# mLSTM inter-chunk term for the middle chunks: paired split-precision state matmuls with a per-row scale, masking in place, and reshuffled tiles and deferred work

A Trainium2 kernel in Tile, reviewed for correctness before it was run.

## The reference

~~~python
import jax, jax.numpy as jnp
from jax import lax
import numpy as np
D_MODEL = 1024
BATCH = 1
SEQ = 512
DEPTH = 1
F32 = jnp.float32
EPS = 1e-6
MEM_LEN = 256
GRID_W = 64
CONV_W = 3
ML_HEADS = 4
ML_HEAD_DIM = 128
ML_WIDTH = ML_HEADS * ML_HEAD_DIM
ML_CHUNK = 64
NA_HEADS = 8
NA_HEAD_DIM = 64
NA_WIDTH = NA_HEADS * NA_HEAD_DIM
NA_WIN_ROWS_MAX = 8
NA_WIN_COLS = 16
XA_HEADS = 4
XA_HEAD_DIM = 128
XA_WIDTH = XA_HEADS * XA_HEAD_DIM
N_BRANCHES = 3
D_FF = 2816
IN_SPLITS = (ML_WIDTH, ML_WIDTH, ML_WIDTH, ML_WIDTH, 4 * ML_HEADS, 3 * NA_WIDTH, XA_WIDTH, N_BRANCHES * D_MODEL)
IN_WIDTH = sum(IN_SPLITS)
NEG_INIT = -1e30
kernel_name = "hybrid_mlstm_natten_memxattn_block"
def rms_norm(x, g):
    xf = x.astype(F32)
    y = xf * lax.rsqrt(jnp.mean(xf * xf, axis=-1, keepdims=True) + EPS)
    return (y * g.astype(F32)).astype(x.dtype)
def dwconv3(x, w, b):
    xp = jnp.pad(x, ((0, 0), (1, 1), (0, 0)))
    return xp[:, :-2] * w[0] + xp[:, 1:-1] * w[1] + xp[:, 2:] * w[2] + b
def mlstm_chunkwise(q, k, v, i_pre, f_pre):
    B, H, S, Dh = q.shape
    L = ML_CHUNK
    NC = S // L
    q = q.astype(F32).reshape(B, H, NC, L, Dh) * (Dh ** -0.5)
    k = k.astype(F32).reshape(B, H, NC, L, Dh)
    v = v.astype(F32).reshape(B, H, NC, L, Dh)
    log_f = jax.nn.log_sigmoid(f_pre.astype(F32)).reshape(B, H, NC, L)
    log_i = i_pre.astype(F32).reshape(B, H, NC, L)
    a = jnp.cumsum(log_f, axis=-1)
    g = a[..., -1]
    w_end = g[..., None] - a + log_i
    m_end = jnp.max(w_end, axis=-1)
    def step(carry, xs):
        C, n, m = carry
        k_c, v_c, w_c, mw_c, g_c = xs
        m_new = jnp.maximum(g_c + m, mw_c)
        decay = jnp.exp(g_c + m - m_new)
        wt = jnp.exp(w_c - m_new[..., None])
        C_new = decay[..., None, None] * C + jnp.einsum('bhl,bhld,bhle->bhde', wt, v_c, k_c)
        n_new = decay[..., None] * n + jnp.einsum('bhl,bhle->bhe', wt, k_c)
        return (C_new, n_new, m_new), (C, n, m)
    init = (jnp.zeros((B, H, Dh, Dh), F32), jnp.zeros((B, H, Dh), F32), jnp.full((B, H), NEG_INIT, F32))
    xs = (jnp.moveaxis(k, 2, 0), jnp.moveaxis(v, 2, 0), jnp.moveaxis(w_end, 2, 0),
          jnp.moveaxis(m_end, 2, 0), jnp.moveaxis(g, 2, 0))
    _, (C_prev, n_prev, m_prev) = lax.scan(step, init, xs)
    C_prev = jnp.moveaxis(C_prev, 0, 2)
    n_prev = jnp.moveaxis(n_prev, 0, 2)
    m_prev = jnp.moveaxis(m_prev, 0, 2)
    causal = jnp.tril(jnp.ones((L, L), dtype=bool))
    D = a[..., :, None] - a[..., None, :] + log_i[..., None, :]
    D = jnp.where(causal, D, -jnp.inf)
    inter_log = a + m_prev[..., None]
    m_j = jnp.maximum(inter_log, jnp.max(D, axis=-1))
    qk = jnp.einsum('bhcjd,bhcsd->bhcjs', q, k)
    P = jnp.exp(D - m_j[..., None]) * qk
    inter_w = jnp.exp(inter_log - m_j)
    num = jnp.einsum('bhcjs,bhcsd->bhcjd', P, v) + inter_w[..., None] * jnp.einsum('bhcde,bhcje->bhcjd', C_prev, q)
    den = jnp.sum(P, axis=-1) + inter_w * jnp.einsum('bhce,bhcje->bhcj', n_prev, q)
    h = num / jnp.maximum(jnp.abs(den), jnp.exp(-m_j))[..., None]
    return h.reshape(B, H, S, Dh)
def mlstm_branch(q_pre, k_pre, v, o_pre, gates, w_conv, b_conv, b_ig, b_fg, norm_g):
    B, S, _ = q_pre.shape
    qk = jax.nn.silu(dwconv3(jnp.concatenate([q_pre, k_pre], axis=-1), w_conv, b_conv))
    q, k = jnp.split(qk, 2, axis=-1)
    heads = lambda t: t.reshape(B, S, ML_HEADS, ML_HEAD_DIM).transpose(0, 2, 1, 3)
    qh, kh, vh = heads(q), heads(k), heads(v)
    gt = gates.astype(F32).reshape(B, S, 4, ML_HEADS).transpose(2, 0, 3, 1)
    b_ig = b_ig.astype(F32)
    b_fg = b_fg.astype(F32)
    i_fw = gt[0] + b_ig[0][None, :, None]
    f_fw = gt[1] + b_fg[0][None, :, None]
    i_bw = gt[2] + b_ig[1][None, :, None]
    f_bw = gt[3] + b_fg[1][None, :, None]
    h_fw = mlstm_chunkwise(qh, kh, vh, i_fw, f_fw)
    flip = lambda t: jnp.flip(t, axis=2)
    h_bw = flip(mlstm_chunkwise(flip(qh), flip(kh), flip(vh), flip(i_bw), flip(f_bw)))
    h = h_fw + h_bw
    h = h * lax.rsqrt(jnp.mean(h * h, axis=-1, keepdims=True) + EPS)
    h = h * norm_g.astype(F32).reshape(ML_HEADS, 1, ML_HEAD_DIM)
    h = h.transpose(0, 2, 1, 3).reshape(B, S, ML_WIDTH)
    return (jax.nn.sigmoid(o_pre.astype(F32)) * h).astype(q_pre.dtype)
def neighbourhood_attention(q, k, v, rpb):
    B, S, _ = q.shape
    rows = S // GRID_W
    kr = min(NA_WIN_ROWS_MAX, rows)
    grid = lambda t: t.reshape(B, rows, GRID_W, NA_HEADS, NA_HEAD_DIM).transpose(0, 3, 1, 2, 4)
    qg, kg, vg = grid(q).astype(F32), grid(k), grid(v)
    r = jnp.arange(rows)
    row_start = jnp.clip(r - kr // 2, 0, rows - kr)
    row_idx = row_start[:, None] + jnp.arange(kr)[None, :]
    k_band = kg[:, :, row_idx].astype(F32)
    v_band = vg[:, :, row_idx].astype(F32)
    c = jnp.arange(GRID_W)
    col_start = jnp.clip(c - NA_WIN_COLS // 2, 0, GRID_W - NA_WIN_COLS)
    col_ok = (c[None, :] >= col_start[:, None]) & (c[None, :] < col_start[:, None] + NA_WIN_COLS)
    dr = row_idx - r[:, None] + (NA_WIN_ROWS_MAX - 1)
    dc = jnp.clip(c[None, :] - c[:, None] + (NA_WIN_COLS - 1), 0, 2 * NA_WIN_COLS - 2)
    bias = rpb.astype(F32)[:, dr[:, None, :, None], dc[None, :, None, :]]
    s = jnp.einsum('bhrcd,bhrkjd->bhrckj', qg, k_band) * (NA_HEAD_DIM ** -0.5) + bias[None]
    s = jnp.where(col_ok[None, None, None, :, None, :], s, -jnp.inf)
    p = jax.nn.softmax(s.reshape(B, NA_HEADS, rows, GRID_W, kr * GRID_W), axis=-1).reshape(s.shape)
    o = jnp.einsum('bhrckj,bhrkjd->bhrcd', p, v_band)
    return o.transpose(0, 2, 3, 1, 4).reshape(B, S, NA_WIDTH).astype(q.dtype)
def memory_cross_attention(q, mem_k, mem_v):
    B, S, _ = q.shape
    M = mem_k.shape[1]
    qh = q.reshape(B, S, XA_HEADS, XA_HEAD_DIM).astype(F32)
    kh = mem_k.reshape(B, M, XA_HEADS, XA_HEAD_DIM).astype(F32)
    vh = mem_v.reshape(B, M, XA_HEADS, XA_HEAD_DIM).astype(F32)
    s = jnp.einsum('bshd,bmhd->bhsm', qh, kh) * (XA_HEAD_DIM ** -0.5)
    p = jax.nn.softmax(s, axis=-1)
    o = jnp.einsum('bhsm,bmhd->bshd', p, vh)
    return o.reshape(B, S, XA_WIDTH).astype(q.dtype)
def conv_glu_ffn(h, w_up, w_conv, b_conv, w_down):
    a, u = jnp.split(h @ w_up, 2, axis=-1)
    return (jax.nn.gelu(dwconv3(a, w_conv, b_conv)) * u) @ w_down
def setup_inputs(seed: int = 0) -> dict:
    key = jax.random.key(seed)
    ks = jax.random.split(key, 24)
    def dense(k, shape, fan_in):
        return jax.random.normal(k, shape, F32) * (fan_in ** -0.5)
    def gain(k, shape):
        return 1.0 + 0.05 * jax.random.normal(k, shape, F32)
    def small(k, shape, scale):
        return scale * jax.random.normal(k, shape, F32)
    L = DEPTH
    return {
        "x": jax.random.normal(ks[0], (BATCH, SEQ, D_MODEL), F32),
        "mem": jax.random.normal(ks[1], (BATCH, MEM_LEN, D_MODEL), F32),
        "mix_norm_g": gain(ks[2], (L, D_MODEL)),
        "w_in": dense(ks[3], (L, D_MODEL, IN_WIDTH), D_MODEL),
        "b_ml_igate": small(ks[4], (L, 2, ML_HEADS), 0.1),
        "b_ml_fgate": jnp.linspace(3.0, 6.0, ML_HEADS, dtype=F32) + small(ks[5], (L, 2, ML_HEADS), 0.1),
        "w_ml_conv": dense(ks[6], (L, CONV_W, 2 * ML_WIDTH), CONV_W),
        "b_ml_conv": small(ks[7], (L, 2 * ML_WIDTH), 0.02),
        "ml_norm_g": gain(ks[8], (L, ML_WIDTH)),
        "na_rpb": small(ks[9], (L, NA_HEADS, 2 * NA_WIN_ROWS_MAX - 1, 2 * NA_WIN_COLS - 1), 0.1),
        "mem_norm_g": gain(ks[10], (L, D_MODEL)),
        "w_mem_kv": dense(ks[11], (L, D_MODEL, 2 * XA_WIDTH), D_MODEL),
        "b_merge_gate": small(ks[12], (L, N_BRANCHES * D_MODEL), 0.02),
        "w_br_ml": dense(ks[13], (L, ML_WIDTH, D_MODEL), ML_WIDTH),
        "w_br_na": dense(ks[14], (L, NA_WIDTH, D_MODEL), NA_WIDTH),
        "w_br_xa": dense(ks[15], (L, XA_WIDTH, D_MODEL), XA_WIDTH),
        "w_out": dense(ks[16], (L, D_MODEL, D_MODEL), D_MODEL),
        "ffn_norm_g": gain(ks[17], (L, D_MODEL)),
        "w_ffn_up": dense(ks[18], (L, D_MODEL, 2 * D_FF), D_MODEL),
        "w_ffn_conv": dense(ks[19], (L, CONV_W, D_FF), CONV_W),
        "b_ffn_conv": small(ks[20], (L, D_FF), 0.02),
        "w_ffn_down": dense(ks[21], (L, D_FF, D_MODEL), D_FF),
        "final_norm_g": gain(ks[22], (D_MODEL,)),
    }
def reference(x, mem, mix_norm_g, w_in, b_ml_igate, b_ml_fgate, w_ml_conv, b_ml_conv, ml_norm_g,
              na_rpb, mem_norm_g, w_mem_kv, b_merge_gate, w_br_ml, w_br_na, w_br_xa, w_out,
              ffn_norm_g, w_ffn_up, w_ffn_conv, b_ffn_conv, w_ffn_down, final_norm_g):
    split_points = [int(p) for p in np.cumsum(IN_SPLITS)[:-1]]
    for l in range(DEPTH):
        h = rms_norm(x, mix_norm_g[l])
        proj = h @ w_in[l]
        ml_q, ml_k, ml_v, ml_o, ml_gates, na_qkv, xa_q, merge_pre = jnp.split(proj, split_points, axis=-1)
        y_ml = mlstm_branch(ml_q, ml_k, ml_v, ml_o, ml_gates, w_ml_conv[l], b_ml_conv[l],
                            b_ml_igate[l], b_ml_fgate[l], ml_norm_g[l])
        na_q, na_k, na_v = jnp.split(na_qkv, 3, axis=-1)
        y_na = neighbourhood_attention(na_q, na_k, na_v, na_rpb[l])
        mem_k, mem_v = jnp.split(rms_norm(mem, mem_norm_g[l]) @ w_mem_kv[l], 2, axis=-1)
        y_xa = memory_cross_attention(xa_q, mem_k, mem_v)
        gates = jax.nn.sigmoid((merge_pre + b_merge_gate[l]).astype(F32)).astype(x.dtype)
        g_ml, g_na, g_xa = jnp.split(gates, N_BRANCHES, axis=-1)
        merged = g_ml * (y_ml @ w_br_ml[l]) + g_na * (y_na @ w_br_na[l]) + g_xa * (y_xa @ w_br_xa[l])
        x = x + merged @ w_out[l]
        x = x + conv_glu_ffn(rms_norm(x, ffn_norm_g[l]), w_ffn_up[l], w_ffn_conv[l], b_ffn_conv[l], w_ffn_down[l])
    return rms_norm(x, final_norm_g)
_drawn_inputs = setup_inputs
def setup_inputs(seed=0):
    import zlib
    import numpy as np
    out = dict(_drawn_inputs(seed))
    spreads = {}
    factors = {'b_ml_igate': 36.913,
     'b_ml_conv': 8.0,
     'ml_norm_g': 14.486,
     'na_rpb': 26.037,
     'mem_norm_g': 8.0,
     'b_merge_gate': 8.0,
     'b_ffn_conv': 16.286,
     'ffn_norm_g': 4.592}
    for name, (base, spread) in spreads.items():
        noise = np.random.default_rng([zlib.crc32(name.encode()), seed]).standard_normal(out[name].shape)
        drawn = base * np.exp(spread * noise) if base else spread * noise
        out[name] = __import__('jax').numpy.asarray(drawn.astype(out[name].dtype))
    for name, factor in factors.items():
        out[name] = (out[name] * factor).astype(out[name].dtype)
    return out
~~~

## The kernel before

This version passed the check below.

Parts that the change does not touch are left out, as marked.

~~~python
import math
from contextlib import ExitStack
import numpy as np
import concourse.bass as bass
import concourse.tile as tile
from concourse import mybir
from concourse.masks import make_identity
from concourse._compat import with_exitstack
F32 = mybir.dt.float32
F32R = mybir.dt.float32r
AF = mybir.ActivationFunctionType
ALU = mybir.AluOpType
AX = mybir.AxisListType
P = 128
S = 512
D = 1024
KT = D // P
NT = S // P
M = 256
DFF = 2816
FT = DFF // P
HF = FT // 2
LF = KT - 2
NU = 15
WARM = 14
RM, RB = 0.7, 1.25
RATE = 1.0
EPS = 1e-6
NEG = -1e30
BW = 1088
GAP = 16
HI256 = 48
HWD, HWT = 544, 576
UNIT = 2112
ROWS, GW = 8, 64
CW = (0, 8, 24, 32)
C_ML = (128.0 ** -0.5) / 4.0
XSC = 128.0 ** -0.5
GK = math.sqrt(2.0 / math.pi) * 0.044715
GC = 1.0 / 0.044715
TMC, TMK = (272, 512, 256), (4, 2, 4)
CUTS = ((0, 128, 256, 512, 1024), (0, 1024))
VEC = {}
# ... lines 44 to 48 left out
NVEC = _o
def block_list():
    L = []
# ... lines 52 to 79 left out
BLOCKS = block_list()
BINDEX = {}
# ... lines 82 to 85 left out
WTOTAL = _off
BCOLS = {n: (lambda k: P) for n in ("mlk", "o", "xaq", "memk", "naq", "nak", "g", "out", "ua", "uu", "dn")}
# ... lines 88 to 92 left out
def hybrid_block(ctx, tc, xg, xT, memT, wflat, vecs, gbias, nabias, outa, outb, outc):
    nc = tc.nc
    V, A, G, PE, SY = nc.vector, nc.scalar, nc.gpsimd, nc.tensor, nc.sync
    cp = ctx.enter_context(tc.tile_pool(name="cp", bufs=1))
    wp = ctx.enter_context(tc.tile_pool(name="wp", bufs=3))
    up = ctx.enter_context(tc.tile_pool(name="up", bufs=NU))
    sp = ctx.enter_context(tc.tile_pool(name="sp", bufs=7))
    tp = ctx.enter_context(tc.tile_pool(name="tp", bufs=2))
    mmp = ctx.enter_context(tc.tile_pool(name="mmp", bufs=4, space=bass.MemoryType.PSUM))
    atp = ctx.enter_context(tc.tile_pool(name="atp", bufs=4, space=bass.MemoryType.PSUM))
    dp = ctx.enter_context(tc.tile_pool(name="dp", bufs=1, space=bass.MemoryType.DRAM))
    uid = [0]
    def nm(s):
        uid[0] += 1
        return f"{s}_{uid[0]}"
    def unit(dt=F32):
        return up.tile([P, UNIT], dt, tag="unit", name=nm("u"))
    def scr(n=512):
        return sp.tile([P, S], F32, tag="scr", name=nm("s"))[:, :n]
    def tiny(n):
        return tp.tile([P, 32], F32, tag="tiny", name=nm("y"), bufs=12)[:, :n]
    def mmps():
        return mmp.tile([P, 512], F32, tag="mm", name=nm("mm"))
    def atps():
        return atp.tile([P, 512], F32, tag="at", name=nm("at"))
    raws, split = {}, {}
    RAW_AHEAD, SPLIT_AHEAD = 3, 1
    st = {"raw": 0, "split": 0}
    def emit_raw(i):
        key, n = BLOCKS[i]
        _, off, _ = BINDEX[key]
        r = wp.tile([P, BW], F32, tag="raw", name=nm("wr"), bufs=3)
# ... lines 125 to 141 left out
    def emit_split(i):
# ... lines 143 to 146 left out
        for a, b in hs:
# ... lines 148 to 150 left out
            else:
                h = wp.tile([P, HWT], F32R, tag="hi", name=nm("wh"), bufs=4)
                l = wp.tile([P, HWT], F32R, tag="lo", name=nm("wl"), bufs=4)
# ... lines 154 to 165 left out
    def weights(key):
# ... lines 167 to 173 left out
        return split.pop(i)
    def mm3(ps, lh, ll, rh, rl, start, stop):
        PE.matmul(ps, lh, rh, start=start, stop=False)
        PE.matmul(ps, lh, rl, start=False, stop=False)
        st["mm"] = PE.matmul(ps, ll, rh, start=False, stop=stop).ins
    def split_act(h, l, src, scale=1.0):
        A.activation(h, src, AF.Copy, scale=scale)
        V.scalar_tensor_tensor(l, src, scale, h.bitcast(F32), op0=ALU.mult, op1=ALU.subtract)
    vec = cp.tile([P, NVEC], F32, name="vec")
    gbf = cp.tile([P, 272], F32, name="gbf")
# ... lines 184 to 197 left out
    xgt = cp.tile([P, KT + S], F32, name="xgt")
# ... lines 199 to 218 left out
    cp.tile([P, GAP], F32, name="gap")
    ident = cp.tile([P, P], F32, name="ident")
    make_identity(nc, ident)
    ones = cp.tile([P, P], F32, name="ones")
    G.memset(ones, 1.0)
    onesr = cp.tile([P, P], F32R, name="onesr")
    G.memset(onesr.bitcast(F32), 1.0)
    nhalf = cp.tile([P, 16], F32, name="nhalf")
    G.memset(nhalf, -0.5)
    msk = []
    for d in range(2):
        sgn = 1 if d == 0 else -1
        m = cp.tile([P, P], F32, name=f"msk{d}")
# ... lines 232 to 236 left out
    for i in range(2):
        t = cp.tile([P, 514], F32, name=f"pad{i}")
# ... lines 239 to 241 left out
    mgbh = cp.tile([P, 24], F32, name="mgbh")
    V.tensor_scalar(mgbh, vec[:, VEC["mgb"]:VEC["mgb"] + 24], 0.5, None, op0=ALU.mult)
    ngh = cp.tile([P, 4], F32, name="ngh")
    V.tensor_scalar(ngh, vec[:, VEC["mlng"]:VEC["mlng"] + 4], 0.5, None, op0=ALU.mult)
    def two_parts(acc, ntok):
        h, l = [sp.tile([P, S], F32R, tag="scr", name=nm("s"))[:, :ntok] for _ in range(2)]
# ... lines 248 to 250 left out
    def folded(acc, ntok):
        lo, hi = slice(0, P // 2), slice(P // 2, P)
        t, parts = scr(ntok), sp.tile([P, S], F32R, tag="scr", name=nm("s"))[:, :ntok]
# ... lines 254 to 263 left out
    def rstd_cols(ps, ntok, tag, n=D):
# ... lines 265 to 269 left out
        col = cp.tile([P, nt], F32, name=f"rc_{tag}")
        st["pool"] = G.tensor_tensor(col, v, nhalf[:, :nt], op=ALU.pow).ins
        return col
    def rstd_wide(ps, ntok, tag, n=D):
        v, y = scr(ntok), scr(ntok)
        rb = cp.tile([P, ntok], F32, name=f"rb_{tag}", tag=f"rb{ntok}", bufs=1) if tag else scr(ntok)
# ... lines 276 to 282 left out
    XH = [hx[k // 4 * 2][:, (k % 4) * S:(k % 4 + 1) * S] for k in range(KT)]
    XL = [hx[k // 4 * 2 + 1][:, (k % 4) * S:(k % 4 + 1) * S] for k in range(KT)]
    acc = cp.tile([P, S], F32, name="acc_x", tag="acc", bufs=1)
# ... lines 286 to 317 left out
    late = []
    def flush():
        while late:
            late.pop(0)()
    def proj(key, XHs, XLs, n=S, at={}, ps=None):
        ws = weights(key)
        k0 = 0 if ps is None else 1
        if ps is None:
            ps = mmps()
        for k in range(k0, KT):
            mm3(ps[:, :n], ws[k][0], ws[k][1], XHs[k], XLs[k], k == 0, k == KT - 1)
            if k == 1:
                flush()
            if k in at:
                at[k]()
# ... lines 333 to 335 left out
    for k in range(KT):
        if k % 2 == 0:
            ws = weights(("mlq", k // 2))
        while done < min(KT, k + 1 + (k > 2)):
            x_part(done)
            done += 1
        wh, wl = ws[k % 2]
        if k == 1:
            for w, x in ((wh, XH), (wh, XL), (wl, XH)):
                for f in range(4):
                    PE.matmul(ps_q[f], w[:, f * P:(f + 1) * P], x[1], start=False, stop=False)
            continue
        for f in range(4):
            fs = slice(f * P, (f + 1) * P)
            if k == 0 and f == 0:
                hs = (slice(0, S // 2), slice(S // 2, S))
                for h in hs:
                    x_low(h)
                for i, (w, x, j) in enumerate(((wh, XH, 0), (wl, XH, 0), (wh, XH, 1), (wl, XH, 1), (wh, XL, 0), (wh, XL, 1))):
                    PE.matmul(ps_q[0][:, hs[j]], w[:, fs], x[0][:, hs[j]], start=i == 0, stop=False)
                continue
            mm3(ps_q[f], wh[:, fs], wl[:, fs], XH[k], XL[k], k == 0, k == KT - 1)
        if k == 0:
            ku = unit(F32R)
            kh, kl = ku[:, :2 * P], ku[:, S:S + 2 * P]
            split_act(kh, kl, wk)
            for f in range(2):
                fs = slice(f * P, (f + 1) * P)
                mm3(ps_k[f], kh[:, fs], kl[:, fs], XH[0], XL[0], True, False)
    xsum = folded(acc, S)
    def x_norm():
        ps = square_sums(xsum, S)
        norm.extend([rstd_wide(ps, S, "x"), rstd_cols(ps, S, "x")])
    proj(("mlk", 0), XH, XL, ps=ps_k[0], at={3: x_norm})
    proj(("mlk", 1), XH, XL, ps=ps_k[1])
    rb, rc = norm
    SY.dma_start(gbf, gbias.partition_broadcast(P))
    rcc = cp.tile([P, NT], F32, name="rcc")
    V.tensor_scalar(rcc, rc, C_ML, None, op0=ALU.mult)
    npad = [0]
    def conv(ps, rbt, w, b, i, n):
# ... lines 377 to 379 left out
        t1 = scr()
        A.activation(t1, pad[:, 0:512], AF.Identity, scale=vcol(w, i), bias=vcol(b, i))
        V.scalar_tensor_tensor(t1, pad[:, 1:513], vcol(w, n + i), t1, op0=ALU.mult, op1=ALU.add)
        V.scalar_tensor_tensor(t1, pad[:, 2:514], vcol(w, 2 * n + i), t1, op0=ALU.mult, op1=ALU.add)
        return t1
    def silu2(dst, sl, c):
        th = scr()
        A.activation(th, c, AF.Tanh, scale=0.5)
        V.scalar_tensor_tensor(dst[:, sl], th, 1.0, c, op0=ALU.add, op1=ALU.mult)
    qT, kT = unit(), unit()
    for f in range(4):
        silu2(qT, slice(f * S, (f + 1) * S), conv(ps_q[f], rb, "mlw", "mlb", f, 8))
    for f in range(4):
        ps = ps_k[f] if f < 2 else proj(("mlk", f), XH, XL)
        silu2(kT, slice(f * S, (f + 1) * S), conv(ps, rb, "mlw", "mlb", 4 + f, 8))
    mh_u, ml_u = unit(F32R), unit(F32R)
    MH = [mh_u[:, k * M:(k + 1) * M] for k in range(KT)]
    ML = [ml_u[:, k * M:(k + 1) * M] for k in range(KT)]
    macc = cp.tile([P, M], F32, name="acc_m")
    def mem_part(kp):
# ... lines 400 to 403 left out
        for i in range(2):
            k = 2 * kp + i
            split_act(MH[k], ML[k], t[:, i * M:(i + 1) * M], vcol("mem_g", k))
            if k == 0:
                V.scalar_tensor_tensor(macc, sq[:, :M], EPS * D / P, sq[:, M:2 * M], op0=ALU.add, op1=ALU.add)
            elif k > 1:
                V.tensor_tensor(macc, macc, sq[:, i * M:(i + 1) * M], op=ALU.add)
    Gt = cp.tile([P, NT, 16], F32, name="Gt")
# ... lines 412 to 414 left out
    nav_d = dp.tile([S, 1024], F32R, name="nav_d")
    for c in range(3):
        n, nk = TMC[c], TMK[c]
        pss = [(mmps if c % 2 else atps)() for _ in range(NT)]
        for h in range(KT // nk):
            ws = weights(("tm", c, h))
            for t in range(NT):
                tsl = slice(t * P, (t + 1) * P)
                for k in range(nk):
                    kk = nk * h + k
                    ps = pss[t][:, :n]
                    mm3(ps, XH[kk][:, tsl], XL[kk][:, tsl], ws[k][0], ws[k][1], kk == 0, kk == KT - 1)
        for t in range(NT):
            ps = pss[t]
            if c == 0:
                V.scalar_tensor_tensor(Gt[:, t, :], ps[:, :16], rc[:, t:t + 1], gb, op0=ALU.mult, op1=ALU.add)
            if c < 2:
                o = 16 if c == 0 else 0
                A.activation(va[:, t, 2 * c:2 * c + 2, 0:128],
                             ps[:, o:o + 256].rearrange("p (h c) -> p h c", h=2), AF.Copy, scale=rcc[:, t:t + 1])
            if c > 0:
                nv = sp.tile([P, S], F32R, tag="scr", name=nm("nv"))[:, :512]
                nvv = nv.rearrange("p (q y d) -> p q y d", q=2, y=4)
                pv = ps[:, n - 256:n].rearrange("p (q e d) -> p q e d", q=2, e=2)
                A.activation(nvv[:, :, 0:4:3, :], pv, AF.Copy, scale=rc[:, t:t + 1])
                for q in range(2):
                    V.scalar_tensor_tensor(nvv[:, q, 1:3, :], pv[:, q], rc[:, t:t + 1], nvv[:, q, 0:4:3, :].bitcast(F32),
                                           op0=ALU.mult, op1=ALU.subtract)
                G.dma_start(nav_d[t * P:(t + 1) * P, (c - 1) * 512:c * 512], nv)
    nav_v = nav_d.rearrange("(a r w) f -> a r w f", a=2, r=4)
    def load_vwin(hp):
# ... lines 446 to 452 left out
        return vw
    ml = {}
    def ml_prep():
        gv = Gt.rearrange("p t (d k h) -> p t d k h", d=2, k=2)
        T4 = lambda a: a.rearrange("p (t d h) -> p t d h", t=4, d=2)
        f = tiny(32)
        V.tensor_copy(T4(f), gv[:, :, :, 1, :])
        af = tiny(32)
        V.scalar_tensor_tensor(af, f, -1.0, f, op0=ALU.mult, op1=ALU.max)
        e = tiny(32)
        A.activation(e, af, AF.Exp, scale=-1.0)
        r = tiny(32)
        V.tensor_scalar(r, e, 2.0, None, op0=ALU.add)
        V.reciprocal(r, r)
        z = tiny(32)
# ... lines 468 to 470 left out
        p = tiny(32)
        V.tensor_scalar(p, z2, 1.0 / 15.0, None, op0=ALU.mult)
        for c in (13, 11, 9, 7, 5, 3):
            V.scalar_tensor_tensor(p, p, 1.0 / c, z2, op0=ALU.add, op1=ALU.mult)
        V.scalar_tensor_tensor(p, p, 1.0, z, op0=ALU.add, op1=ALU.mult)
        mn = tiny(32)
        V.tensor_scalar(mn, f, 0.0, None, op0=ALU.min)
        lf = cp.tile([P, 32], F32, name="lf")
        V.scalar_tensor_tensor(lf, p, -2.0, mn, op0=ALU.mult, op1=ALU.add)
        yield
        lfc = cp.tile([P, NT, 100], F32, name="lfc")
        with tc.issue_after(st["pool"]):
            G.memset(lfc, 0.0)
        for d in range(2):
            V.tensor_copy(lfc[:, :, 32 * d:32 * d + 4], T4(lf)[:, :, d, :])
            V.tensor_copy(lfc[:, :, 64 + 32 * d:68 + 32 * d], gv[:, :, d, 0, :])
        pl = atps()
        for t in range(NT):
            PE.transpose(pl[:100, t * P:(t + 1) * P], lfc[:, t, :], ident)
        lr = scr()
        A.activation(lr[:36], pl[:36, :], AF.Copy)
# ... lines 492 to 495 left out
        on = tp.tile([P, 2 * M], F32, tag="nab", name=nm("on"))
        with tc.issue_after(st["pool"]):
            G.memset(on[:36], 1.0)
        onv = on.rearrange("p (t c) -> p t c", t=NT)
        G.memset(onv[0:4, :, 0:1], 0.0)
        G.memset(onv[32:36, :, P - 1:P], 0.0)
        cu = tp.tile([P, 2 * M], F32, tag="nab", name=nm("cu"))
        with tc.issue_after(st["pool"]):
            G.memset(cu[:36], 0.0)
        V.tensor_tensor_scan(cu[0:4, :], on[0:4, :], lr[0:4, :], 0.0, op0=ALU.mult, op1=ALU.add)
# ... lines 506 to 509 left out
        rd = dp.tile([2, 4, S], F32, name="rd")
        yield
        V.tensor_tensor(rr[:36], cu[:36], mr[:36], op=ALU.subtract)
        for d in range(2):
            G.dma_start(rd[d], rr[32 * d:32 * d + 4, :])
        yield
        pm = atps()
        pmv = pm[:, :400].rearrange("p (t c) -> p t c", t=NT)
        for t in range(NT):
            PE.transpose(pmv[:, t, :], mr[:100, t * P:(t + 1) * P], ident[:100, :100])
        em = cp.tile([P, NT, 36], F32, name="em")
        cp.tile([P, NT, 38], F32, name="gap2")
        A.activation(lfc, pmv, AF.Copy)
        A.activation(em, pmv[:, :, 0:36], AF.Exp, scale=-1.0)
        def spread():
            ends = (lfc[:, :, 0:96].rearrange("p t (x c) -> p t x c", x=3)[:, :, 0:3:2, 0:4],
                    lfc[:, :, 4:100].rearrange("p t (x c) -> p t x c", x=3)[:, :, 0:3:2, 28:32])
            pt = atps()
            for d, e in ((0, P - 1), (1, 0)):
                PE.matmul(pt[:, 32 * d:32 * d + 32], ident[:, e:e + 1].to_broadcast([P, P]), ends[d],
                          start=True, stop=True)
            mt = cp.tile([P, 2, 4, 2, 4], F32, name="mt")
            V.tensor_copy(mt.rearrange("p d t x h -> p (d t x h)"), pt[:, :64])
            mh, tot = (mt[:, :, :, x, :].rearrange("p d t h -> p t d h") for x in range(2))
            V.tensor_tensor(tot, tot, mh, op=ALU.subtract)
            bi = cp.tile([P, 2, 4, 4], F32, name="bi")
            wt = cp.tile([P, 2, 4, 4], F32, name="wt")
            dec = cp.tile([P, 2, 2, 4], F32, name="dec")
            for d in range(2):
                V.tensor_tensor(bi[:, d], gv[:, :, d, 0, :], lfc[:, :, 64 + 32 * d:68 + 32 * d], op=ALU.subtract)
                V.tensor_tensor(wt[:, d], bi[:, d], tot[:, :, d, :], op=ALU.add)
                V.tensor_tensor(dec[:, d], tot[:, 1:3, d, :], mh[:, 2 * d:2 * d + 2, d, :], op=ALU.add)
            A.activation(wt, wt, AF.Exp)
            st["act"] = A.activation(dec, dec, AF.Exp).ins
            ml.update(bi=bi, mh=mh, wt=wt, dec=dec)
        ml.update(rd=rd, em=em)
        late.append(spread)
    def ml_all():
        yield from ml_prep()
        rd, em = ml["rd"], ml["em"]
        def load_R(h):
            R, rm = [], []
            for d in range(2):
                t = tp.tile([P, S], F32, tag="R", name=nm("R"), bufs=4)
                SY.dma_start(t, rd[d, h].partition_broadcast(P))
                R.append(t)
                rm.append(tp.tile([P, S], F32, tag="R", name=nm("R"), bufs=4))
            return R, rm
        def mask(R, rm):
            for d in range(2):
                with tc.issue_after(st["dve"]):
                    V.tensor_tensor(rm[d].rearrange("p (j c) -> p j c", j=4), R[d].rearrange("p (j c) -> p j c", j=4),
                                    msk[d].unsqueeze(1).to_broadcast([P, 4, P]), op=ALU.add)
        def keys(h):
            pt = atps()
            for J in range(NT):
                PE.transpose(pt[:, J * P:(J + 1) * P], kT[:, h * S + J * P:h * S + (J + 1) * P], ident)
            u = unit(F32R)
            wh, wl = [[u[:, o + 260 * j:o + 260 * j + 258] for j in range(2)] for o in (0, 520)]
            kh, kl = [u[:, o:o + 2 * P] for o in (1040, 1296)]
            ke = scr(2 * P)
            ew = tp.tile([P, S], F32, tag="H", name=nm("ew"), bufs=4)
            ew = [ew[:, o:o + 129] for o in (0, 132)]
            C = []
            A.activation(kh, pt[:, P:3 * P], AF.Copy)
            V.tensor_tensor(kl, pt[:, P:3 * P], kh.bitcast(F32), op=ALU.subtract)
            A.activation(ke.rearrange("p (j c) -> p j c", j=2), pt.rearrange("p (j c) -> p j c", j=4)[:, 0:4:3, :], AF.Copy)
            def weigh():
                wt = ml["wt"]
                for d in range(2):
                    V.tensor_scalar(ew[d], va[:, 3 * d, h, 0:129], wt[:, d, 3 * d, h:h + 1], None, op0=ALU.mult)
                    for j in range(2):
                        ds, col = slice(129 * d, 129 * d + 129), wt[:, d, j + 1, h:h + 1]
                        A.activation(wh[j][:, ds], va[:, j + 1, h, 0:129], AF.Copy, scale=col)
                        st["dve"] = V.scalar_tensor_tensor(wl[j][:, ds], va[:, j + 1, h, 0:129], col,
                                                           wh[j][:, ds].bitcast(F32), op0=ALU.mult,
                                                           op1=ALU.subtract).ins
            late.append(weigh)
            return (ke, kh, kl), (ew, wh, wl), C
        def states(h, k, w, C):
            flush()
            dec = ml["dec"]
            (ke, kh, kl), (ew, wh, wl) = k, w
            pc = [atps() for _ in range(2)]
            po = (0, 130, 0, 131)
            at = lambda J, d: pc[J // 2][:, po[J] + 129 * d:po[J] + 129 * d + 129]
            for J in range(NT):
                if J in (0, 3):
                    e = J // 3
                    PE.matmul(at(J, e), ke[:, e * P:(e + 1) * P], ew[e], start=True, stop=True)
                else:
                    o, js = po[J], slice((J - 1) * P, J * P)
                    mm3(pc[J // 2][:, o:o + 258], kh[:, js], kl[:, js], wh[J - 1], wl[J - 1], True, True)
            for d in range(2):
                t = tp.tile([P, 2 * M], F32, tag="nab", name=nm("C"))
                C.append([t[:, o:o + 129] for o in (0, 132, 264)])
            for d in range(2):
                last = None
                for i in range(3) if d == 0 else range(2, -1, -1):
                    if last is None:
                        A.activation(C[d][i], at(i + d, d), AF.Copy)
                    else:
                        V.scalar_tensor_tensor(C[d][i], C[d][last], dec[:, d, i + d - 1, h:h + 1], at(i + d, d),
                                               op0=ALU.mult, op1=ALU.add)
                    last = i
        def weights_J(h, J, R, rm):
            bi, mh = ml["bi"], ml["mh"]
            js, hs = slice(J * P, (J + 1) * P), slice(h * S + J * P, h * S + (J + 1) * P)
            ps = atps()
            kq = ps[:, 384:512]
            PE.matmul(kq, kT[:, hs], qT[:, hs], start=True, stop=True)
            E = tp.tile([P, 4, P], F32, tag="E", name=nm("E"))
            for d in range(2):
                with tc.issue_after(st["act"]):
                    A.activation(E[:, d, :], rm[d][:, js], AF.Exp, bias=bi[:, d, J, h:h + 1])
            ds = [d for d in range(2) if 0 <= J - 1 + 2 * d < NT]
            for d in ds:
                with tc.issue_after(st["act"]):
                    A.activation(E[:, 2 + d, :], R[d][:, js], AF.Exp, bias=mh[:, J - 1 + 2 * d, d, h:h + 1])
            V.tensor_tensor(E[:, 0:2, :], E[:, 0:2, :], kq.unsqueeze(1).to_broadcast([P, 2, P]), op=ALU.mult)
            a, b = 2 + ds[0], 3 + ds[-1]
            V.tensor_tensor(E[:, a:b, :], E[:, a:b, :], qT[:, hs].unsqueeze(1).to_broadcast([P, b - a, P]), op=ALU.mult)
            return E, ps
        def values_J(h, J, E, ps, C, H, ss):
            js = slice(J * P, (J + 1) * P)
            pv = ps[:, :260].rearrange("p (d c) -> p d c", d=2)
            for d in range(2):
                inter = 0 <= J - 1 + 2 * d < NT
                PE.matmul(pv[:, d, 0:129], E[:, d, :], va[:, J, h, 0:129], start=True, stop=not inter)
                if inter:
                    PE.matmul(pv[:, d, 0:129], E[:, 2 + d, :], C[d][J - 1 + d], start=False, stop=True)
            den = tiny(2)
            A.activation(den, pv[:, :, 128], AF.Abs)
            emv = em[:, J, :].rearrange("p (a b) -> p a b", b=4)
            V.tensor_tensor(den, den, emv[:, 0:9:8, h], op=ALU.max)
            V.reciprocal(den, den)
            A.activation(H[:, js], pv[:, 0, 0:128], AF.Copy, scale=den[:, 0:1])
            V.scalar_tensor_tensor(H[:, js], pv[:, 1, 0:128], den[:, 1:2], H[:, js], op0=ALU.mult, op1=ALU.add)
            sq = scr(128)
            A.activation(sq, H[:, js], AF.Square, accum_out=ss[:, J:J + 1])
        def normalise(H, ss):
            v = tiny(4)
            V.tensor_scalar(v, ss, 1.0 / 128.0, EPS, op0=ALU.mult, op1=ALU.add)
            rs = tiny(4)
            G.tensor_tensor(rs, v, nhalf[:, :4], op=ALU.pow)
            for J in range(NT):
                js = slice(J * P, (J + 1) * P)
                V.tensor_scalar(H[:, js], H[:, js], rs[:, J:J + 1], None, op0=ALU.mult)
        def emit_y(h, H):
            pt = atps()
            for J in range(NT):
                js = slice(J * P, (J + 1) * P)
                PE.transpose(pt[:, js], H[:, js], ident)
            y = scr()
            V.scalar_tensor_tensor(y, pt, ngh[:, h:h + 1], so[0][:, h * S:(h + 1) * S], op0=ALU.mult, op1=ALU.mult)
            hs = slice(h * S, (h + 1) * S)
            if not yml:
                yml.extend([unit(F32R), unit(F32R)])
            split_act(yml[0][:, hs], yml[1][:, hs], y)
        prev = None
        E = None
        R, rm = load_R(0)
        st_h = keys(0)
        yield
        for h in range(4):
            if prev:
                values_J(h - 1, 3, *E, C, *prev)
                normalise(*prev)
            states(h, *st_h)
            C = st_h[2]
            yield
            H = tp.tile([P, S], F32, tag="H", name=nm("H"), bufs=4)
            ss = tiny(4)
            mask(R, rm)
            E = weights_J(h, 0, R, rm)
            yield
            for J in range(1, NT):
                E2 = weights_J(h, J, R, rm)
                if J == 3 and h < 3:
                    R, rm = load_R(h + 1)
                    st_h = keys(h + 1)
                values_J(h, J - 1, *E, C, H, ss)
                E = E2
                if J == 1 and prev:
                    emit_y(h - 1, prev[0])
                yield
            prev = (H, ss)
        values_J(3, 3, *E, C, *prev)
        normalise(*prev)
        yield
        emit_y(3, prev[0])
        yield
    def na_all(nq, nk, vw0, yh, yl):
        QZ = [[tp.tile([P, S], F32R, tag="H", name=nm("QZ"), bufs=4) for _ in range(2)] for _ in range(2)]
        for pair in QZ:
            for e in range(2):
                G.memset(pair[e][64 - 64 * e:128 - 64 * e].bitcast(F32), 0.0)
        def prep(hp):
            qn = nq[:, hp * S:(hp + 1) * S]
            kn = nk[:, hp * S:(hp + 1) * S]
            QL = QZ[hp % 2]
            QS, KS = [], []
            for e in range(2):
                own, oth = slice(64 * e, 64 * e + 64), slice(64 - 64 * e, 128 - 64 * e)
                q2 = tp.tile([P, S], F32R, tag="R", name=nm("QS"), bufs=4)
                k2 = tp.tile([P, S], F32R, tag="R", name=nm("KS"), bufs=4)
                A.activation(q2[own], qn[own], AF.Copy)
                A.activation(k2[own], kn[own], AF.Copy)
                A.activation(q2[oth], qn[own], AF.Copy)
                V.tensor_tensor(k2[oth], kn[own], k2[own].bitcast(F32), op=ALU.subtract)
                V.tensor_tensor(QL[e][own], qn[own], q2[own].bitcast(F32), op=ALU.subtract)
                QS.append(q2)
                KS.append(k2.rearrange("p (r w) -> p r w", r=ROWS))
            return QS, KS, QL
        def bias_tile(i):
            bt = tp.tile([P, 2 * M], F32, tag="nab", name=nm("nab"))
            SY.dma_start(bt, nabias[i // 2, i % 2])
            return bt
        def scores(i, ops, bt):
            QS, KS, QL = ops
# ... lines 730 to 733 left out
            for j in range(2):
                b = 2 * bp + j
                bs = slice(b * P, (b + 1) * P)
                ks = KS[e][:, :, CW[b]:CW[b] + 32]
                PE.matmul(ps[:, j * M:(j + 1) * M], QS[e][:, bs], ks, start=True, stop=False)
                PE.matmul(ps[:, j * M:(j + 1) * M], QL[e][:, bs], ks, start=False, stop=True)
            smv = sm.rearrange("p (a b) -> p a b", a=2)
            for j in range(2):
                js = slice(j * M, (j + 1) * M)
                V.tensor_tensor_reduce(smv[:, j, :], ps[:, js], bt[:, js], 1.0, 2.0 * NEG, ALU.add, ALU.max,
                                       accum_out=mx[:, j:j + 1])
            V.tensor_scalar(mx, mx, -1.0, None, op0=ALU.mult)
            su = tiny(2)
            for j in range(2):
                A.activation(smv[:, j, :], smv[:, j, :], AF.Exp, bias=mx[:, j:j + 1], accum_out=su[:, j:j + 1])
            V.reciprocal(su, su)
            for j in range(2):
                A.activation(smv[:, j, :], smv[:, j, :], AF.Copy, scale=su[:, j:j + 1])
            return sm
        def transposes(i, sm):
            pt = atps()
            for j in range(4):
                PE.transpose(pt[:, j * P:(j + 1) * P], sm[:, j * P:(j + 1) * P], ident)
            pp = []
            for bl in range(2):
                w = tp.tile([P, 4, P], F32R, tag="E", name=nm("w")).rearrange("p a b -> p (a b)")
                wv = w[:, :512].rearrange("p (k x q) -> p k x q", k=2, x=2)
                src = pt[:, bl * 256:(bl + 1) * 256].rearrange("p (k q) -> p k q", k=2)
                A.activation(wv[:, :, 0, :], src, AF.Copy)
                V.tensor_tensor(wv[:, :, 1, :], src, wv[:, :, 0, :].bitcast(F32), op=ALU.subtract)
                pp.append(w)
            return pp
        def values(i, pp, vw):
            e, bp = (i // 2) % 2, i % 2
            py = atps()
            for bl in range(2):
                for hf in range(2):
                    c = (2 * (2 * bp + bl) + hf) * 256 + e * P
                    PE.matmul(py[:, bl * 256:(bl + 1) * 256], vw[:, c:c + P], pp[bl][:, hf * 256:(hf + 1) * 256],
                              start=hf == 0, stop=hf == 1)
            return py
        def store(i, py):
            h, bp = i // 2, i % 2
            e = h % 2
            hs, es, os = slice(h // 2 * S, (h // 2 + 1) * S), slice(64 * e, 64 * e + 64), slice(64 - 64 * e, 128 - 64 * e)
            pv = py.rearrange("p (b x q) -> p b x q", b=2, x=2)
            y = scr(256)
            yv = y.rearrange("p (b q) -> p b q", b=2)
            A.activation(yv[es], pv[os, :, 0, :], AF.Copy)
            V.tensor_tensor(yv[es], yv[es], pv[es, :, 1, :], op=ALU.add)
            V.tensor_tensor(yv[es], yv[es], pv[es, :, 0, :], op=ALU.add)
            bs = slice(2 * bp, 2 * bp + 2)
            y4 = y[es].rearrange("p (b r c) -> p b r c", b=2, r=ROWS)
            yhv = yh[es, hs].rearrange("p (r b c) -> p b r c", r=ROWS, b=4)[:, bs]
            ylv = yl[es, hs].rearrange("p (r b c) -> p b r c", r=ROWS, b=4)[:, bs]
            for b in range(2):
                A.activation(yhv[:, b], y4[:, b], AF.Copy)
                V.tensor_tensor(ylv[:, b], y4[:, b], yhv[:, b].bitcast(F32), op=ALU.subtract)
        n = 16
        ops = prep(0)
# ... lines 794 to 797 left out
        for t in range(n + 2):
            if t < n:
                nb = bias_tile(t + 1) if t + 1 < n else None
                sms[t] = scores(t, ops, bt)
                bt = nb
# ... lines 803 to 813 left out
    def xa_all(xq, mk, mv, yh, yl):
        rt = lambda: tp.tile([P, S], F32R, tag="R", name=nm("X"), bufs=4)
        vv = lambda a: a.rearrange("p (m c) -> p m c", m=2)
        def prep(h):
            q, k = (rt(), rt()), rt()
            split_act(q[0], q[1], xq[:, h * S:(h + 1) * S])
            k = (k[:, :M], k[:, M:])
            split_act(k[0], k[1], mk[:, h * M:(h + 1) * M])
            return q, k
        def prep_v(h):
            v = rt()
            v = (v[:, :M], v[:, M:])
            split_act(vv(v[0]), vv(v[1]), vv(mv)[:, :, h * P:(h + 1) * P])
            return v
        def scores(tq, q, k):
            ps = atps()
            for i in range(2):
                t = 2 * tq + i
                tsl = slice(t * P, (t + 1) * P)
                mm3(ps[:, i * M:(i + 1) * M], q[0][:, tsl], q[1][:, tsl], k[0], k[1], True, True)
            mx = tiny(2)
            psv = ps.rearrange("p (a b) -> p a b", a=2)
            V.tensor_reduce(mx, psv, axis=AX.X, op=ALU.max, negate=True)
            V.tensor_scalar(mx, mx, XSC, None, op0=ALU.mult)
            sm = scr()
            su = tiny(2)
            for i in range(2):
                A.activation(sm[:, i * M:(i + 1) * M], psv[:, i, :], AF.Exp, scale=XSC, bias=mx[:, i:i + 1],
                             accum_out=su[:, i:i + 1])
            V.reciprocal(su, su)
            for i in range(2):
                V.tensor_scalar(sm[:, i * M:(i + 1) * M], sm[:, i * M:(i + 1) * M], su[:, i:i + 1], None, op0=ALU.mult)
            return sm
        def transposes(tq, sm, pT):
            pt = atps()
            for i in range(2):
                for hf in range(2):
                    PE.transpose(pt[:, (2 * hf + i) * P:(2 * hf + i + 1) * P],
                                 sm[:, i * M + hf * P:i * M + (hf + 1) * P], ident)
            for hf in range(2):
                ms = slice(tq * M, (tq + 1) * M)
                split_act(pT[hf][0][:, ms], pT[hf][1][:, ms], pt[:, hf * M:(hf + 1) * M])
        def values(h, v, pT):
            py = atps()
            for hf in range(2):
                vs = slice(hf * P, (hf + 1) * P)
                mm3(py, v[0][:, vs], v[1][:, vs], pT[hf][0], pT[hf][1], hf == 0, hf == 1)
            hs = slice(h * S, (h + 1) * S)
            split_act(yh[:, hs], yl[:, hs], py)
        q, k = prep(0)
        yield
        prev = None
        for h in range(4):
            sm = [scores(tq, q, k) for tq in range(2)]
            if prev:
                values(h - 1, *prev)
            yield
            v = prep_v(h)
            pT = [[sp.tile([P, S], F32R, tag="scr", name=nm("s"))[:, :S] for _ in range(2)] for _ in range(2)]
            for tq in range(2):
                transposes(tq, sm[tq], pT)
            prev = (v, pT)
            if h < 3:
                q, k = prep(h + 1)
            yield
        values(3, *prev)
        yield
    gens = []
# ... lines 882 to 893 left out
    so = []
    gens.append(ml_all())
    xq = unit()
    for f in range(4):
# ... lines 898 to 901 left out
    for f in range(4):
        ps = proj(("o", f), XH, XL)
        t = scr()
        V.tensor_tensor(t, ps, rb, op=ALU.mult)
        A.activation(t, t, AF.Tanh, scale=0.5)
        if f == 0:
            so.append(unit())
            msum = folded(macc, M)
        if f == 1:
# ... lines 911 to 991 left out
    GH = [mhu[k // 4 * 2][:, (k % 4) * S:(k % 4 + 1) * S] for k in range(KT)]
    GL = [mhu[k // 4 * 2 + 1][:, (k % 4) * S:(k % 4 + 1) * S] for k in range(KT)]
# ... lines 994 to 998 left out
    HH = [h2[k // 4 * 2][:, (k % 4) * S:(k % 4 + 1) * S] for k in range(KT)]
    HL = [h2[k // 4 * 2 + 1][:, (k % 4) * S:(k % 4 + 1) * S] for k in range(KT)]
    acc2 = cp.tile([P, S], F32, name="acc_2", tag="acc", bufs=1)
# ... lines 1002 to 1013 left out
    acc3 = cp.tile([P, S], F32, name="acc_3", tag="acc", bufs=1)
# ... lines 1015 to 1125 left out
    for hh in range(2):
        gu = [unit(F32R) for _ in range(6)]
        UH = [gu[k // 4][:, (k % 4) * S:(k % 4 + 1) * S] for k in range(HF)]
        UL = [gu[3 + k // 4][:, (k % 4) * S:(k % 4 + 1) * S] for k in range(HF)]
# ... lines 1130 to 1261 left out
def kernel(**inputs):
# ... lines 1263 to 1267 left out
    args = {k: nc.dram_tensor(k, v.shape, mybir.dt.from_np(v.dtype), kind="ExternalInput").ap() for k, v in arrays.items()}
    oa = nc.dram_tensor("outa", (D, S // 2), F32, kind="ExternalOutput").ap()
    ob = nc.dram_tensor("outb", (P, D), F32, kind="ExternalOutput").ap()
    oc = nc.dram_tensor("outc", (P, D), F32, kind="ExternalOutput").ap()
# ... lines 1272 to 1279 left out
~~~

## The change

For the two middle chunks both directions have a carried state. The version therefore multiplies the raw split query once against a paired 258-column state in float32r, and applies the decay `exp(a - m + m_prev)` afterwards as a per-row scalar. The edge chunks keep their pre-weighted query, now in `eq`, so the separate masked copy `rm` goes away and the mask is added to `R` in place. That frees `R` slots, so the next head's rows can be loaded earlier. The split states reuse the `wh`/`wl` columns and the split query uses spare columns of the same unit; the final row scaling moves to ScalarE and is deferred.

~~~diff
--- before.py
+++ after.py
@@ -538,43 +538,57 @@
             for d in range(2):
                 V.tensor_tensor(bi[:, d], gv[:, :, d, 0, :], lfc[:, :, 64 + 32 * d:68 + 32 * d], op=ALU.subtract)
                 V.tensor_tensor(wt[:, d], bi[:, d], tot[:, :, d, :], op=ALU.add)
                 V.tensor_tensor(dec[:, d], tot[:, 1:3, d, :], mh[:, 2 * d:2 * d + 2, d, :], op=ALU.add)
+            for d in range(2):
+                sc = tot[:, 1:3, d, :]
+                V.tensor_tensor(sc, lfc[:, 1:3, 64 + 32 * d:68 + 32 * d], lfc[:, 1:3, 32 * d:32 * d + 4], op=ALU.subtract)
+                V.tensor_tensor(sc, sc, mh[:, 2 * d:2 * d + 2, d, :], op=ALU.add)
             A.activation(wt, wt, AF.Exp)
+            A.activation(tot[:, 1:3], tot[:, 1:3], AF.Exp)
             st["act"] = A.activation(dec, dec, AF.Exp).ins
-            ml.update(bi=bi, mh=mh, wt=wt, dec=dec)
+            ml.update(bi=bi, mh=mh, wt=wt, dec=dec, sc=tot)
         ml.update(rd=rd, em=em)
         late.append(spread)
     def ml_all():
         yield from ml_prep()
         rd, em = ml["rd"], ml["em"]
         def load_R(h):
-            R, rm = [], []
+            R = []
             for d in range(2):
                 t = tp.tile([P, S], F32, tag="R", name=nm("R"), bufs=4)
                 SY.dma_start(t, rd[d, h].partition_broadcast(P))
                 R.append(t)
-                rm.append(tp.tile([P, S], F32, tag="R", name=nm("R"), bufs=4))
-            return R, rm
-        def mask(R, rm):
+            return R
+        def edges(h, R, eq):
+            mh = ml["mh"]
+            for i in range(2):
+                J, d = 3 * i, 1 - i
+                A.activation(eq[:, i, :], R[d][:, J * P:(J + 1) * P], AF.Exp, bias=mh[:, J - 1 + 2 * d, d, h:h + 1])
+            qe = qT[:, h * S:(h + 1) * S].rearrange("p (j c) -> p j c", j=4)[:, 0:4:3, :]
+            V.tensor_tensor(eq, eq, qe, op=ALU.mult)
             for d in range(2):
-                with tc.issue_after(st["dve"]):
-                    V.tensor_tensor(rm[d].rearrange("p (j c) -> p j c", j=4), R[d].rearrange("p (j c) -> p j c", j=4),
-                                    msk[d].unsqueeze(1).to_broadcast([P, 4, P]), op=ALU.add)
-        def keys(h):
+                r4 = R[d].rearrange("p (j c) -> p j c", j=4)
+                V.tensor_tensor(r4, r4, msk[d].unsqueeze(1).to_broadcast([P, 4, P]), op=ALU.add)
+        def keys(h, R):
             pt = atps()
             for J in range(NT):
                 PE.transpose(pt[:, J * P:(J + 1) * P], kT[:, h * S + J * P:h * S + (J + 1) * P], ident)
             u = unit(F32R)
             wh, wl = [[u[:, o + 260 * j:o + 260 * j + 258] for j in range(2)] for o in (0, 520)]
             kh, kl = [u[:, o:o + 2 * P] for o in (1040, 1296)]
-            ke = scr(2 * P)
-            ew = tp.tile([P, S], F32, tag="H", name=nm("ew"), bufs=4)
-            ew = [ew[:, o:o + 129] for o in (0, 132)]
+            ke = scr()
+            ee = tp.tile([P, S], F32, tag="H", name=nm("ee"), bufs=4)
+            eq = ee[:, :2 * P].rearrange("p (i c) -> p i c", i=2)
+            ew = [t[:, 2 * P:2 * P + 129] for t in (ke, ee)]
+            q = [u[:, o:o + 2 * P] for o in (1552, 1808)]
             C = []
             A.activation(kh, pt[:, P:3 * P], AF.Copy)
             V.tensor_tensor(kl, pt[:, P:3 * P], kh.bitcast(F32), op=ALU.subtract)
-            A.activation(ke.rearrange("p (j c) -> p j c", j=2), pt.rearrange("p (j c) -> p j c", j=4)[:, 0:4:3, :], AF.Copy)
+            qs = qT[:, h * S + P:h * S + 3 * P]
+            A.activation(q[0], qs, AF.Copy)
+            V.tensor_tensor(q[1], qs, q[0].bitcast(F32), op=ALU.subtract)
+            A.activation(ke[:, :2 * P].rearrange("p (j c) -> p j c", j=2), pt.rearrange("p (j c) -> p j c", j=4)[:, 0:4:3, :], AF.Copy)
             def weigh():
                 wt = ml["wt"]
                 for d in range(2):
                     V.tensor_scalar(ew[d], va[:, 3 * d, h, 0:129], wt[:, d, 3 * d, h:h + 1], None, op0=ALU.mult)
@@ -584,10 +598,12 @@
                         st["dve"] = V.scalar_tensor_tensor(wl[j][:, ds], va[:, j + 1, h, 0:129], col,
                                                            wh[j][:, ds].bitcast(F32), op0=ALU.mult,
                                                            op1=ALU.subtract).ins
             late.append(weigh)
-            return (ke, kh, kl), (ew, wh, wl), C
-        def states(h, k, w, C):
+            if h > 0:
+                late.append(lambda: edges(h, R, eq))
+            return (ke, kh, kl), (ew, wh, wl), C, q, eq, R
+        def states(h, k, w, C, q, eq, R):
             flush()
             dec = ml["dec"]
             (ke, kh, kl), (ew, wh, wl) = k, w
             pc = [atps() for _ in range(2)]
@@ -599,11 +615,12 @@
                     PE.matmul(at(J, e), ke[:, e * P:(e + 1) * P], ew[e], start=True, stop=True)
                 else:
                     o, js = po[J], slice((J - 1) * P, J * P)
                     mm3(pc[J // 2][:, o:o + 258], kh[:, js], kl[:, js], wh[J - 1], wl[J - 1], True, True)
-            for d in range(2):
-                t = tp.tile([P, 2 * M], F32, tag="nab", name=nm("C"))
-                C.append([t[:, o:o + 129] for o in (0, 132, 264)])
+            tj = [tp.tile([P, 2 * M], F32, tag="nab", name=nm("C")) for _ in range(2)]
+            pair = lambda j, d: tj[j][:, 129 * d:129 * d + 129]
+            one = [t[:, 258:387] for t in tj]
+            C.extend([[pair(0, 0), pair(1, 0), one[0]], [one[1], pair(0, 1), pair(1, 1)]])
             for d in range(2):
                 last = None
                 for i in range(3) if d == 0 else range(2, -1, -1):
                     if last is None:
@@ -611,51 +628,64 @@
                     else:
                         V.scalar_tensor_tensor(C[d][i], C[d][last], dec[:, d, i + d - 1, h:h + 1], at(i + d, d),
                                                op0=ALU.mult, op1=ALU.add)
                     last = i
-        def weights_J(h, J, R, rm):
-            bi, mh = ml["bi"], ml["mh"]
+            for j in range(2):
+                split_act(wh[j], wl[j], tj[j][:, :258])
+        def weights_J(h, J, R):
+            bi = ml["bi"]
             js, hs = slice(J * P, (J + 1) * P), slice(h * S + J * P, h * S + (J + 1) * P)
             ps = atps()
             kq = ps[:, 384:512]
             PE.matmul(kq, kT[:, hs], qT[:, hs], start=True, stop=True)
-            E = tp.tile([P, 4, P], F32, tag="E", name=nm("E"))
+            E = tp.tile([P, 4, P], F32, tag="E", name=nm("E"))[:, 0:2, :]
             for d in range(2):
                 with tc.issue_after(st["act"]):
-                    A.activation(E[:, d, :], rm[d][:, js], AF.Exp, bias=bi[:, d, J, h:h + 1])
-            ds = [d for d in range(2) if 0 <= J - 1 + 2 * d < NT]
-            for d in ds:
-                with tc.issue_after(st["act"]):
-                    A.activation(E[:, 2 + d, :], R[d][:, js], AF.Exp, bias=mh[:, J - 1 + 2 * d, d, h:h + 1])
-            V.tensor_tensor(E[:, 0:2, :], E[:, 0:2, :], kq.unsqueeze(1).to_broadcast([P, 2, P]), op=ALU.mult)
-            a, b = 2 + ds[0], 3 + ds[-1]
-            V.tensor_tensor(E[:, a:b, :], E[:, a:b, :], qT[:, hs].unsqueeze(1).to_broadcast([P, b - a, P]), op=ALU.mult)
+                    A.activation(E[:, d, :], R[d][:, js], AF.Exp, bias=bi[:, d, J, h:h + 1])
+            V.tensor_tensor(E, E, kq.unsqueeze(1).to_broadcast([P, 2, P]), op=ALU.mult)
             return E, ps
-        def values_J(h, J, E, ps, C, H, ss):
+        def values_J(h, J, E, ps, k, w, C, q, eq, R, H, ss):
             js = slice(J * P, (J + 1) * P)
             pv = ps[:, :260].rearrange("p (d c) -> p d c", d=2)
             for d in range(2):
-                inter = 0 <= J - 1 + 2 * d < NT
+                inter = (J, d) in ((0, 1), (NT - 1, 0))
                 PE.matmul(pv[:, d, 0:129], E[:, d, :], va[:, J, h, 0:129], start=True, stop=not inter)
                 if inter:
-                    PE.matmul(pv[:, d, 0:129], E[:, 2 + d, :], C[d][J - 1 + d], start=False, stop=True)
+                    PE.matmul(pv[:, d, 0:129], eq[:, J // (NT - 1), :], C[d][J - 1 + d], start=False, stop=True)
             den = tiny(2)
-            A.activation(den, pv[:, :, 128], AF.Abs)
+            both = J in (1, 2)
+            if both:
+                pi = mmps()[:, :258]
+                qs = slice((J - 1) * P, J * P)
+                mm3(pi, q[0][:, qs], q[1][:, qs], w[1][J - 1], w[2][J - 1], True, True)
+                pi = pi.rearrange("p (d c) -> p d c", d=2)
+                sc = ml["sc"][:, J, :, h]
+                V.tensor_tensor(den, pi[:, :, 128], sc, op=ALU.mult)
+                V.tensor_tensor(den, den, pv[:, :, 128], op=ALU.add)
+                A.activation(den, den, AF.Abs)
+            else:
+                A.activation(den, pv[:, :, 128], AF.Abs)
             emv = em[:, J, :].rearrange("p (a b) -> p a b", b=4)
             V.tensor_tensor(den, den, emv[:, 0:9:8, h], op=ALU.max)
             V.reciprocal(den, den)
             A.activation(H[:, js], pv[:, 0, 0:128], AF.Copy, scale=den[:, 0:1])
             V.scalar_tensor_tensor(H[:, js], pv[:, 1, 0:128], den[:, 1:2], H[:, js], op0=ALU.mult, op1=ALU.add)
+            if both:
+                V.tensor_tensor(den, den, sc, op=ALU.mult)
+                for d in range(2):
+                    V.scalar_tensor_tensor(H[:, js], pi[:, d, 0:128], den[:, d:d + 1], H[:, js], op0=ALU.mult, op1=ALU.add)
             sq = scr(128)
             A.activation(sq, H[:, js], AF.Square, accum_out=ss[:, J:J + 1])
         def normalise(H, ss):
             v = tiny(4)
             V.tensor_scalar(v, ss, 1.0 / 128.0, EPS, op0=ALU.mult, op1=ALU.add)
             rs = tiny(4)
             G.tensor_tensor(rs, v, nhalf[:, :4], op=ALU.pow)
-            for J in range(NT):
-                js = slice(J * P, (J + 1) * P)
-                V.tensor_scalar(H[:, js], H[:, js], rs[:, J:J + 1], None, op0=ALU.mult)
+            def scale():
+                for J in range(NT):
+                    js = slice(J * P, (J + 1) * P)
+                    A.activation(H[:, js], H[:, js], AF.Copy, scale=rs[:, J:J + 1])
+            late.append(scale)
         def emit_y(h, H):
             pt = atps()
             for J in range(NT):
                 js = slice(J * P, (J + 1) * P)
@@ -667,36 +697,40 @@
                 yml.extend([unit(F32R), unit(F32R)])
             split_act(yml[0][:, hs], yml[1][:, hs], y)
         prev = None
         E = None
-        R, rm = load_R(0)
-        st_h = keys(0)
+        R = load_R(0)
+        st_h = keys(0, R)
         yield
         for h in range(4):
             if prev:
-                values_J(h - 1, 3, *E, C, *prev)
+                values_J(h - 1, 3, *E, *own, *prev)
                 normalise(*prev)
             states(h, *st_h)
-            C = st_h[2]
+            own = st_h
+            R = own[-1]
+            if h < 3:
+                R2 = load_R(h + 1)
             yield
             H = tp.tile([P, S], F32, tag="H", name=nm("H"), bufs=4)
             ss = tiny(4)
-            mask(R, rm)
-            E = weights_J(h, 0, R, rm)
+            if h == 0:
+                edges(0, R, own[-2])
+            E = weights_J(h, 0, R)
             yield
             for J in range(1, NT):
-                E2 = weights_J(h, J, R, rm)
+                E2 = weights_J(h, J, R)
                 if J == 3 and h < 3:
-                    R, rm = load_R(h + 1)
-                    st_h = keys(h + 1)
-                values_J(h, J - 1, *E, C, H, ss)
+                    st_h = keys(h + 1, R2)
+                values_J(h, J - 1, *E, *own, H, ss)
                 E = E2
                 if J == 1 and prev:
                     emit_y(h - 1, prev[0])
                 yield
             prev = (H, ss)
-        values_J(3, 3, *E, C, *prev)
+        values_J(3, 3, *E, *own, *prev)
         normalise(*prev)
+        flush()
         yield
         emit_y(3, prev[0])
         yield
     def na_all(nq, nk, vw0, yh, yl):
~~~

## The check

The check is the build for the chip, then a run in the instruction-level simulator with its race detector on. The run must end, and the outputs must be finite and agree with the reference within bounds. The ways it can end:

A. it passes
B. a data race: two accesses to the same memory (SBUF, PSUM or DRAM) that nothing orders, a PSUM bank conflict among them
C. a semaphore race: a wait that different increments can meet, or an increment or clear that is not ordered with a wait and can change what the wait sees
D. deadlock or hang: instructions wait on each other for ever, whether the build finds the cycle, the simulator stops, or the run times out
E. NaN or inf turns up in an output or on the way
F. wrong values: finite, but they differ from the reference by more than the check allows
G. a read of memory that was never written or still holds another tile's data, or an access out of bounds
H. the build refuses the kernel: no space, an operand or instruction that the hardware rules do not allow, or a check of the builder such as low-precision accumulation
I. the chip stops the program with an error

## The review, before the run

**Scale algebra.** `lfc[:, 1:3, 64+32d…]` holds the in-chunk sum a, and `lfc[:, 1:3, 32d…]` holds m. Adding `mh[:, 2 * d:2 * d + 2, d, :]` matches the old bias index J-1+2d for J=1,2 (2d and 2d+1). `tot` is overwritten only after the first loop has built `wt` and `dec` from it. The exponent is at most about 0, so no inf arises.

**State layout.** `tj[0]` holds C[0][0] at 0:129 and C[1][1] at 129:258, the two states J=1 needs. `tj[1]` holds C[0][1] and C[1][2] for J=2. The edges read C[1][0] (`one[1]`) and C[0][2] (`one[0]`) at 258:387, inside 512. The recurrence writes all 258 columns before `split_act(wh[j], wl[j], tj[j][:, :258])`. That write to `wh`/`wl` follows the state matmuls that read them, a tracked WAR.

**Numerator and denominator.** The denominator gains `pi[:, :, 128]*sc` before Abs and max. H gains `pi*(den*sc)` after the reciprocal, and `den` is rescaled only after both earlier uses in code order. Each new Vector instruction has at most one PSUM operand (`pi` or `pv`), so the one-PSUM-input rule in the Trainium skill's PSUM page holds.

**Edges and in-place mask.** `edges` reads R[1] at chunk 0 with mh index 1, and R[0] at chunk 3 with index 2; both match the old formula. The exponentials precede the in-place `r4` add. For h>0, `edges` is in `late`, and `states(h)` flushes before `weights_J(h, 0)`. For h=0 it is called directly, after the flush that ran `spread`. The lambda binds the arguments of `keys`, not loop variables.

**Unit columns.** `wh`/`wl` end at 1038, `kh`/`kl` span 1040–1552, and `q` spans 1552–2064, below 2112. `ke` and `ee` use 256+129=385 of 512 columns.

**Slots, tag by tag.**
- R (4): two per head, with two heads overlapping. `load_R(h+1)` needs slots whose last readers in `weights_J(h-1, 3)` are already emitted.
- H (4): at most `ee(h)`, `H(h)`, `ee(h+1)` or `H(h-1)`, `ee(h)`, `H(h)`, so three live.
- nab (2): `tj[0]` lives to `values_J(h, 3)`, emitted before `states(h+1)` writes the new pair.
- scr and tiny: lifetimes are essentially unchanged.
- No new persistent tile and no larger tag, so SBUF and PSUM space stay the same.

**PSUM.** `pi` takes one `mm` bank, 258 fp32 = 1032 bytes, in a closed group. The visible projections at this stage hold one bank each out of four. In `pv`, each direction's accumulation finishes before the next `start=True` in that bank: J=0 accumulates only d=1, and J=3 only d=0, which goes first.

**Least trusted place: the lifetime of unit `u`.** It used to die after `states(h)`. Now it lives to `values_J(h, 2)`, which is emitted after `keys(h+1)` has asked for the next unit, so two coexist against `NU = 15`. A plausible count late in the phase is hx 4, qT/kT 2, va_u, xq, so, mkv, yml 2, nq, and two `u`: 15. Even when short, `u(h+1)` can wait, because for its reads of `u` `values_J(h, 2)` depends on nothing in `keys(h+1)`. A cycle would need projections stuck on a missing unit to hold all four `mm` banks ahead of `pi`. The omitted lines prevent a full proof, but the visible code does not build that chain.

**Deferred scaling.** `normalise` appends `scale`; the following `states` flushes it, and the last head has an explicit `flush()` before `emit_y(3, prev[0])`. `emit_y(h-1)` comes later, at J==1.

**Numerics.** Three-term float32r drops only the low·low product, as the states already do. The edges stay fp32. `sc` underflow gives 0 times a finite value.

**Types and shapes.** `pi[:, :, 128]`, `sc` and `den` are all [P,2]. `tot[:, 1:3]` has three free dims, as the existing `nvv` activation does. The argument lists match: `own` has six entries and `E` two.

A 0.81, B 0.02, C 0.01, D 0.07, E 0.01, F 0.04, G 0.01, H 0.03, I 0.00

Forecast: A.

## The result

The version passed the check. It also gave the right result on a Trainium2 chip.

## Why

The run settles that the build accepted the version, that the simulator reported nothing, and that the numbers were within bounds. No run with a part left out is shown, so the slips below were not run.

**The unit that now lives longer.** `u` of `keys` used to end with `states(h)`. It now also carries the split query in `q = [u[:, o:o + 2 * P] for o in (1552, 1808)]` and the split states. Its last reader is `values_J(h, 2)`. In code order `keys(h + 1, R2)` comes first, on the J == 3 pass, and `values_J(h, J - 1, ...)` follows it. If no slot were free, the first write of the new unit would wait on reads that stand after it. Those reads need only data of head h and one `mm` bank, so no visible cycle closes. The build found none. How many of the 15 units are live there cannot be counted from the code shown.

**Reuse of `wh` and `wl`.** The same columns hold the weighted values for the state matmuls, then the split states. In `states` the `mm3` over `wh[J - 1], wl[J - 1]` comes first and `split_act(wh[j], wl[j], tj[j][:, :258])` last, so the overwrite is ordered after the reads. The recurrence fills both 129-column halves of each pair before the split. Splitting before the recurrence would have read unwritten columns.

**State layout.** `values_J` multiplies chunk J by pair J-1, so the pair must be C[0][J-1] beside C[1][J]. `C.extend([[pair(0, 0), pair(1, 0), one[0]], [one[1], pair(0, 1), pair(1, 1)]])` gives exactly that. Exchanging `pair(0, 1)` and `pair(1, 1)` would give finite, wrong values.

**The mask in place.** The mask is now added to `R` itself. Apart from the mask add itself, two unmasked uses remain: chunk 0 of `R[1]` and chunk 3 of `R[0]`, both read by the `AF.Exp` in `edges`. They stand before the `r4` add, so the add is ordered after them. Swapping the two would drop masked entries from the edge terms. For later heads `edges` waits in `late`, and `states` begins with `flush()`, before `weights_J(h, 0, R)`. Head 0 calls it directly. The lambda sits inside `keys`, so `h`, `R` and `eq` belong to that call and do not follow the loop.

**The factored scale.** The old code put `exp(R + mh)` on the query. For a middle chunk this is one number per query row, so it can follow the matmul, where query rows are partitions. `sc` is built from `lfc` at 64 and above, minus `lfc` at 32d, plus `mh[:, 2 * d:2 * d + 2, d, :]`. The index equals the old J-1+2d for J = 1, 2. The write into `tot` follows the loop that reads it for `wt` and `dec`. Merged into one loop, the write into `tot` would have to stay after `wt[:, d]` and `dec[:, d]`, because `dec[:, d]` reads `tot[:, 1:3, d, :]`.

**Order around `den`.** The inter-chunk part is added before `AF.Abs` and the max. `den` is multiplied by `sc` only after the two intra-chunk uses of `den`. Rescaling earlier would have shrunk the intra-chunk term too.

**PSUM.** `pi` is a closed three-matmul group in its own bank. In `ps` the only two-matmul groups left are J = 0, d = 1 and J = 3, d = 0. Each finishes before another `start=True` in that bank, which matters because the Trainium skill's PSUM page says a first matmul clears the accumulate bits over the whole bank.

What stays unsettled is the slack: free units, free `mm` banks beside the omitted projections, and the distance to the numeric bound.

## On a chip

A simulator pass leaves open what real timing and real engine arithmetic do, and the PSUM page of the Trainium skill adds that accumulate bits persist from an earlier kernel; in the code shown, the changed accumulation groups open with `start=True`, so they do not depend on that state. The chip run reported above gave the right result; how often it was repeated is not shown.

## The review in hindsight

The forecast was right. The deciding step was placing `values_J(h, 2)` after `keys(h+1)` in code order and asking whether the earlier code could be needed by the later: "`values_J(h, 2)` depends on nothing in `keys(h+1)`". The layout check of `tj` and the order of `edges` closed two of the places where finite, wrong values could have come from.

One weak spot is real. The list that reaches 15 live units is a guess that leans on code that is not printed, so it could support neither safety nor danger; the dependence argument carried the conclusion alone. That argument also passed over the `at` bank that the `pt` of `keys` holds while the copy into the new unit waits. It does no harm here, because `values_J(h, 2)` already has its `ps` and takes `pi` from `mmps`, but it belonged in the count. "essentially unchanged" for `scr` and `tiny` was also stated without a count.

## What to carry to other kernels

When a change packs new data into spare columns of an existing tile, find the new last reader and see whether it stands after the next request for that tag; if so, check that the reader needs nothing held behind that request. When a separate masked copy is replaced by masking in place, list every remaining unmasked reader and confirm that each comes before the write in code order. When a factor moves from an operand to after the matmul, check that it does not vary along the contracted dimension, that it is applied along the output axis it belongs to, and, where a denominator is built from the same operand, that it enters there as well as in the numerator.
